# A change to a kernel

A Trainium2 kernel in raw Bass. Each change is traced through the code before it is run; then its result is given, and at the end why.

## The inputs

From the reference program:

~~~python
D_MODEL = 1024
BATCH = 1
SEQ = 512
DEPTH = 2
CHUNK = 64
Q_BLOCK = 128
EPS = 1e-6
MLA_HEADS = 6
MLA_Q_RANK = 256
MLA_KV_RANK = 128
MLA_NOPE = 64
MLA_ROPE = 32
MLA_V = 64
ROPE_THETA = 10000.0
DIFF_HEADS = 6
DIFF_QK = 32
DIFF_V = 2 * DIFF_QK
CH_HEADS = 4
CH_HD = 64
CH_LEFT = 8
CH_BAND = (CH_LEFT + 1) * CHUNK
REL_MAX = 256
N_REL = REL_MAX + CHUNK
MLA_WIDTH = MLA_HEADS * MLA_V
DIFF_WIDTH = DIFF_HEADS * DIFF_V
CH_WIDTH = CH_HEADS * CH_HD
MIX_WIDTH = MLA_WIDTH + DIFF_WIDTH + CH_WIDTH
IN_MLA = MLA_Q_RANK + MLA_KV_RANK + MLA_ROPE
IN_DIFF = 2 * DIFF_HEADS * 2 * DIFF_QK + DIFF_HEADS * DIFF_V
IN_CH = 3 * CH_WIDTH
IN_WIDTH = IN_MLA + IN_DIFF + IN_CH
D_FF = 2816
CONV_W = 3
DEPTH_2 = 1
N_HEADS_ATTN = 8
HEAD_DIM = 64
D_ATTN = N_HEADS_ATTN * HEAD_DIM
D_SSM = D_MODEL // 2
SSM_GROUP = 16
N_SSM_GROUPS = D_SSM // SSM_GROUP
SSM_STATE = 64
DT_MIN = 1e-3
DT_MAX = 1e-1
N_EXPERT_GROUPS = 4
EXPERTS_PER_GROUP = 8
TOP_K = 2
D_EXPERT = D_MODEL // 4
def setup_inputs(seed=0):
    out = dict(first_inputs(seed))
    for name, value in second_inputs(seed + 1).items():
        if name != "x":
            out[name + "_2"] = value
    return out
def setup_inputs(seed=0):
    import zlib
    import numpy as np
    out = dict(_drawn_inputs(seed))
    spreads = {}
    factors = {'mla_q_norm': 3.001,
     'mla_kv_norm': 2.957,
     'diff_norm': 3.172,
     'mla_out_norm': 2.887,
     'chunk_out_norm': 4.49,
     'norm_mix_g_2': 2.827,
     'q_norm_g_2': 7.855,
     'k_norm_g_2': 5.667,
     'ssm_A_re_2': 64.0,
     'ssm_B_im_2': 2.765,
     'ssm_C_re_2': 2.673,
     'b_router_group_2': 29.057,
     'b_router_expert_2': 8.0,
     'ssm_C_im_2': 2.835,
     'norm_ffn_g_2': 3.905}
    for name, (base, spread) in spreads.items():
        noise = np.random.default_rng([zlib.crc32(name.encode()), seed]).standard_normal(out[name].shape)
        drawn = base * np.exp(spread * noise) if base else spread * noise
        out[name] = __import__('jax').numpy.asarray(drawn.astype(out[name].dtype))
    for name, factor in factors.items():
        out[name] = (out[name] * factor).astype(out[name].dtype)
    return out
~~~

## The kernel

This version passes the check below. Parts that the changes do not touch are left out, as marked.

~~~python
import math
from contextlib import ExitStack
import concourse.bass as bass
from concourse import mybir
F32 = mybir.dt.float32
F32R = mybir.dt.float32r
I32 = mybir.dt.int32
ALU = mybir.AluOpType
ACT = mybir.ActivationFunctionType
AX_X = mybir.AxisListType.X
P = 128
T = 512
D = 1024
KD = D // P
NQ = T // P
LAYERS = 2
EPS = 1e-6
Q_RANK, KV_RANK, NOPE, ROPE, MLA_H, MLA_V = 256, 128, 64, 32, 6, 64
DIFF_H, DIFF_QK, DIFF_V = 6, 32, 64
CH_H, CH_HD, CHUNK, REL_MAX = 4, 64, 64, 256
D_FF = 2816
JF = D_FF // P
MLA_SCALE = (NOPE + ROPE) ** -0.5
DIFF_SCALE = DIFF_QK ** -0.5
CH_SCALE = CH_HD ** -0.5
# ... lines 26 to 28 left out
SLOT = 2 * KD * P
RING = 3
FEATURE_BLOCKS = 7
TOKEN_BLOCKS = 3
BLOCKS_PROJ = FEATURE_BLOCKS + TOKEN_BLOCKS
BLOCKS_MLA = 2
BLOCKS_OUT = 4
BLOCKS_FFN_IN = JF
BLOCKS_FFN_OUT = 2 * KD
BLOCK_MLA = BLOCKS_PROJ
BLOCK_OUT = BLOCK_MLA + BLOCKS_MLA
BLOCK_FFN_IN = BLOCK_OUT + BLOCKS_OUT
BLOCK_FFN_OUT = BLOCK_FFN_IN + BLOCKS_FFN_IN
LAYER_BLOCKS = BLOCK_FFN_OUT + BLOCKS_FFN_OUT
assert LAYER_BLOCKS % RING == 0
BODY = 2 * RING
SPLIT_FFN = BLOCKS_PROJ + BLOCKS_OUT
SPLIT_OUT = SPLIT_FFN + JF
SPLITS = SPLIT_OUT + BLOCKS_FFN_OUT
# ... lines 48 to 51 left out
PAR = {}
# ... lines 53 to 56 left out
    PAR[_name] = (_at, _at + _n)
    _at += _n
PAR_W = _at
CON = {}
# ... lines 61 to 81 left out
PAIR = 2 * NQ
PAIRS = HEADS // 2
assert all({PBLOCKS[t][0] for t in range(p * PAIR, p * PAIR + PAIR)} == {PBLOCKS[p * PAIR][0]} for p in range(PAIRS))
EXTRA_PROBS = 10
# ... lines 86 to 90 left out
VALUE_LAG = LAG + 2
# ... lines 92 to 101 left out
        pair, kc = divmod(t - VALUE_LAG - PAIR + 1, PAIR)
# ... lines 103 to 107 left out
def layer_outputs():
# ... lines 109 to 118 left out
    out += [(name, m) for m in range(KD) for name in ("ffn_half", "ffn_out")]
    return out
# ... lines 121 to 126 stand in the diff
    if n < FEATURE_BLOCKS:
# ... lines 128 to 150 left out
ST = SG * SN // P
# ... lines 152 to 160 left out
STEPS = NE // 2
# ... lines 162 to 189 left out
        pair, kc = divmod(t - VALUE_LAG2 - PAIR + 1, PAIR)
# ... lines 191 to 201 left out
    for pair in range(0, ST, 2):
# ... lines 203 to 217 left out
def done2(*name):
    return SECOND0 + PLACE2[name]
# ... lines 220 to 241 left out
def build(nc, a, out):
    with ExitStack() as ctx:
        def sb(name, shape, dt=F32):
            return ctx.enter_context(nc.sbuf_tensor(name, shape, dt))
        def sem(name):
            return ctx.enter_context(nc.semaphore(name))
# ... lines 248 to 256 left out
        par = sb("par", [P, PAR_W])
        con2 = sb("con2", [P, CON2_W])
        posc_i = sb("posc_i", [P, NQ], I32)
        posc = sb("posc", [P, NQ])
        lam = sb("lam", [P, 8])
        lamp = sb("lamp", [P, 2 * DIFF_QK])
        gdiff = sb("gdiff", [P, 3])
        rstd = sb("rstd", [P, 2, T])
# ... lines 265 to 269 left out
        rel = extra[:, 0:CH_H * T].rearrange("p (h t) -> p h t", h=CH_H)
        trig = extra[:, 4 * T:5 * T]
        pos_i = extra[:, 5 * T:6 * T].bitcast(I32)
        tmp = [extra[:, (2 + EXTRA_PROBS + n) * T:(3 + EXTRA_PROBS + n) * T] for n in range(4)]
# ... lines 274 to 279 left out
        work = sb("work", [P, 22 * 1024])
# ... lines 281 to 305 left out
        s5 = sb("s5", [P, 20, ST])
        s5r, s5cr, s5ci, s5nci, s5ang, s5sc, s5a, s5b, s5den, s5t = (
# ... lines 308 to 311 left out
        act_high = [act_high_first[:, n, :] for n in range(EARLY)] + [h_high[:, n, :] for n in range(KD)]
# ... lines 313 to 318 stand in the diff
        va = part(NQ * FH * FD).rearrange("p (c v) -> p c v", c=NQ)
        us = part(YT * T).rearrange("p (c t) -> p c t", c=YT)
# ... lines 321 to 359 left out
        bank = [ctx.enter_context(nc.psum_tensor(f"bank{b}", [P, T], F32)) for b in range(8)]
        def c(name, n=None):
            lo, hi = CON[name]
            return con[:, lo:hi] if n is None else con[:, lo + n:lo + n + 1]
        def c2(name, n=None):
            lo, hi = CON2[name]
            return con2[:, lo:hi] if n is None else con2[:, lo + n:lo + n + 1]
        def g(name, n):
# ... lines 368 to 375 stand in the diff
        trig_angle = sem("trig_angle")
        trig_sin = sem("trig_sin")
        tables = sem("tables")
        squares = sem("squares")
        logs = sem("logs")
        rstd_ready = sem("rstd_ready")
        normed = sem("normed")
# ... lines 383 to 391 left out
        lam_step = sem("lam_step")
        lam_exp = sem("lam_exp")
# ... lines 394 to 407 left out
        x_added = sem("x_added")
# ... lines 409 to 421 left out
        ffn_act = sem("ffn_act")
        layer_end = sem("layer_end")
        stored = sem("stored")
        s5_step = sem("s5_step")
        s5_act = sem("s5_act")
# ... lines 427 to 495 left out
        block = ctx.enter_context(nc.Block())
# ... lines 497 to 506 stand in the diff
                else:
# ... lines 508 to 517 stand in the diff
                    load(l, FEATURE_BLOCKS + n, a["w_token"][l * TOKEN_BLOCKS + n, :, 0:w])
                load(l, BLOCK_MLA, a["w_uq"][l])
# ... lines 520 to 604 left out
        def _(pe):
            order = []
            def finish(ins, *name):
                order.append(name)
                return ins.then_inc(pe_done, 1)
# ... lines 610 to 627 stand in the diff
                    return pe.matmul(dst, low[:, at], h_high[:, k, :], start=False, stop=k == KD - 1)
                def first_two(i, n0, slot, names, b0=0):
                    pe.wait_ge(w_split, l * SPLITS + (n0 + 1))
# ... lines 631 to 779 left out
                for m in range(KD):
                    if m >= 2:
                        pe.wait_ge(x_added, l * (2 * KD) + (KD + m - 1))
                    for b, name in enumerate(("ffn_half", "ffn_out")):
                        pe.wait_ge(w_split, l * SPLITS + (SPLIT_OUT + 2 * m + b + 1))
                        low = w_low[(BLOCK_FFN_OUT + 2 * m + b) % RING]
                        for k in range(JF // 2):
# ... lines 787 to 790 left out
                            dst = bank[4 + m % 2][:]
                            pe.matmul(dst, w_high[b][:, at], act_high[kk], start=kk == 0, stop=False)
                            pe.matmul(dst, w_high[b][:, at], act_low[:, kk, :], start=False, stop=False)
                            ins = pe.matmul(dst, low[:, at], act_high[kk], start=False, stop=kk == JF - 1)
# ... lines 795 to 802 stand in the diff
            for t in range(YT):
# ... lines 804 to 810 stand in the diff
            for k in range(KD):
# ... lines 812 to 943 left out
            for m in range(KD):
# ... lines 945 to 947 left out
                for k in range(KD):
                    if m == 0:
                        pe.wait_ge(mixed, k + 1)
# ... lines 951 to 957 stand in the diff
# ... lines 958 to 1195 left out
        def _(act):
            def root(i):
# ... lines 1198 to 1231 stand in the diff
                    elif t == 3:
                        act.wait_ge(roped, l * (MLA_H + 2) + 1)
                        act.activation(stat[:, 0, 0:1], c("eps"), ACT.Copy).then_inc(feature_out, 1)
# ... lines 1235 to 1237 left out
                    else:
                        scale = 1.0 if 7 <= t < 10 or t >= 12 else (c("diff_q", t - 4) if t < 7 else CH_SCALE)
                        dst = {4: 0, 5: 1, 6: 2, 7: 3, 8: 4, 9: 5, 10: 6, 11: 7, 12: 8, 13: 9}[t]
# ... lines 1241 to 1292 left out
                for n in range(5):
                    act.wait_ge(out_logs, l * 5 + (n + 1))
                    act.activation(orst[n][:], orst[n][:], ACT.Exp, scale=-0.5).then_inc(out_rstd, 1)
                split_high(BLOCKS_PROJ + 1, 1)
# ... lines 1297 to 1309 stand in the diff
                    for s in range(2):
                        act.wait_ge(pe_done, ready + s)
                        if free is not None:
                            act.wait_ge(ffn_act, free)
                        act.activation(conv[2 * par_ + s], bank[2 * par_ + s][:], ACT.Identity,
                                       scale=conv_g(2, s, j), bias=conv_g(3, s, j)).then_inc(conv_base, 1)
# ... lines 1316 to 1318 left out
                def conv_g(tap, s, j):
                    lo = PAR["conv_w"][0] + tap * 2 * JF + s * JF
# ... lines 1321 to 1348 left out
                act_high_parts(EARLY, EARLY + KD)
# ... lines 1350 to 1368 stand in the diff
            act.wait_ge(pe_done, done2("f", 0))
            act.activation(fg[0][0:FH, :], bank[4][0:FH, :], ACT.Identity, bias=c2("b_forget")[0:FH, :]).then_inc(f_out, 1)
            for t in range(8):
                act.wait_ge(pe_done, done2("q" if t < 4 else "k", t % 4))
# ... lines 1373 to 1412 left out
            for u in range(FH * NQ):
                nk = (u % NQ + 1) * P
                act.wait_ge(maxed2, u + 1)
                act.activation(probs2[:, u % PBUF2, 0:nk], probs2[:, u % PBUF2, 0:nk], ACT.Exp, bias=stat[:, 0, u:u + 1],
                               scale=-1.0, accum_out=rsum[:, u:u + 1]).then_inc(exped2, 1)
# ... lines 1418 to 1426 left out
                   .then_inc(expert_down_in[e], 16)
# ... lines 1428 to 1436 stand in the diff
            act.wait_ge(r_step, R_EXP)
            act.activation(rt[:, 5, :, 0:EG], rt[:, 5, :, 0:EG], ACT.Exp).then_inc(r_exp, 1)
            act.activation(rs[:, 4, :], rs[:, 3, :], ACT.Exp).then_inc(r_exp, 1)
# ... lines 1440 to 1459 left out
        def _(dve):
            step = [0]
            def chain(sem_, ins, base=0):
                step[0] += 1
                ins.then_inc(sem_, 1)
                dve.wait_ge(sem_, base + step[0])
            def normalise(i, dst, gain):
                dve.wait_ge(rstd_ready, i + 1)
# ... lines 1468 to 1475 stand in the diff
            C3 = TWO_PI - C1 - C2
            MAGIC = 1.5 * 2 ** 23
            made = [0]
            def s5_do(ins):
# ... lines 1480 to 1554 stand in the diff
                    mask_and_lower(n % RING, n % 2, block_words(n), l * SPLITS + (n + 1))
# ... lines 1556 to 1561 left out
                def normalise_and_split(norm, i, gain):
                    dve.wait_ge(rstd_ready, l * 2 + (norm + 1))
                    for k in range(KD + 1):
                        if k < KD:
                            dve.scalar_tensor_tensor(h[:, k, :], x[:, k, :], gain(k), rstd[:, 1, :], ALU.mult, ALU.mult)\
                               .then_inc(normed, 1)
# ... lines 1568 to 1576 stand in the diff
                dve.tensor_tensor(lam[:, 5:6], lam[:, 4:5], g("lam_init", 0), ALU.subtract).then_inc(lam_step, 1)
                lo = PAR["diff_norm"][0]
                dve.tensor_scalar(gdiff[:], par[:, lo:lo + 3], g("one_minus_lam_init", 0), None, ALU.mult).then_inc(lam_step, 1)
                dve.wait_ge(lam_step, l * 5 + 5)
                def rope(src, dst, scale, n):
# ... lines 1582 to 1585 left out
                    dve.scalar_tensor_tensor(rope_tmp[1][64:96, :], src[96:128, :], scale, trig[96:128, :], ALU.mult, ALU.mult)\
# ... lines 1587 to 1593 stand in the diff
                dve.wait_ge(roped, l * (MLA_H + 2) + 1)
# ... lines 1595 to 1600 stand in the diff
                    dve.scalar_tensor_tensor(cqkv[:, k, :], cqkv[:, k, :], gain, tmp[2 if k < 2 else 3][:], ALU.mult, ALU.mult)\
# ... lines 1602 to 1633 left out
                def biased_minimum(u):
                    kind, hd, m, i = MAPS[u]
                    nk = (i + 1) * P
                    dve.wait_ge(pe_done, done(l, "scores", u))
                    s = bank[SCORE_BANKS[u % NSB]][:, 0:nk]
# ... lines 1639 to 1644 stand in the diff
                    near, unit = {"mla": (mask_row[:, T - nk:T], -1.0), "diff": (dist[:, at:at + nk], SLOPES[hd]),
# ... lines 1646 to 1668 left out
                def split_w_out(b):
# ... lines 1670 to 1675 stand in the diff
                    dve.wait_ge(out_rstd, l * 5 + (n + 1))
# ... lines 1677 to 1685 left out
                for m in range(KD):
                    dve.wait_ge(pe_done, done(l, "w_out", m))
# ... lines 1688 to 1699 stand in the diff
                    lo = PAR["conv_w"][0] + tap * 2 * JF + s * JF
# ... lines 1701 to 1742 left out
                dve.wait_ge(pe_done, done(l, "ffn_in", JF - 1, 1))
                split_out(1)
                split_act(EARLY, EARLY + KD)
# ... lines 1746 to 1763 stand in the diff
            dve.tensor_tensor(fg[1][0:FH, :], fg[0][0:FH, :], fg[1][0:FH, :], ALU.max).then_inc(f_step, 1)
# ... lines 1765 to 1887 left out
            for m_ in range(KD):
# ... lines 1889 to 1891 left out
                dve.tensor_tensor(gates[:, m_, :], gates[:, m_, :], bank[m_ % 2][:], ALU.mult).then_inc(mix_step, 1)
                dve.wait_ge(mix_step, m_ + 1)
                dve.tensor_tensor(gates[:, m_, :], gates[:, m_, :], gates[:, KD + m_, :], ALU.add).then_inc(mixed, 1)
# ... lines 1895 to 1901 stand in the diff
                ins.then_inc(r_step, 1)
                dve.wait_ge(r_step, made[0])
# ... lines 1904 to 2026 left out
# ... lines 2027 to 2033 stand in the diff
# ... lines 2034 to 2041 left out
    L = LAYERS
# ... lines 2043 to 2055 left out
    put("inv_freq", np.tile(inv, P // half)[:, None])
    phase = np.zeros((P, 1), f)
    phase[64:96] = math.pi / 2
    put("phase", phase)
    sign = np.ones((P, 1), f)
# ... lines 2061 to 2069 left out
    par = np.zeros((L, P, PAR_W), f)
# ... lines 2071 to 2083 left out
    rel = arr("chunk_rel_bias")[:, :, np.clip(d, -(CHUNK - 1), REL_MAX) + CHUNK - 1]
# ... lines 2085 to 2094 left out
    a["w_feature"] = np.stack([tiles(w_in[l][:, feature[256 * n:256 * n + 256]], 256) for l in range(L) for n in range(FEATURE_BLOCKS)])
# ... lines 2096 to 2106 left out
    a["w_out"] = np.stack([tiles(w[:, 256 * n:256 * n + 256], 256) for w in arr("w_out") for n in range(BLOCKS_OUT)])
# ... lines 2108 to 2114 left out
    con2 = np.zeros((P, CON2_W), f)
# ... lines 2116 to 2157 left out
    def square(w, n_out):
        k = w.shape[0] // P
        t = w.reshape(k, P, -1, P).transpose(2, 1, 0, 3)
        t = t.reshape(-1, n_out, P, k, P).transpose(0, 2, 1, 3, 4)
        return list(t.reshape(t.shape[0], P, -1))
# ... lines 2163 to 2182 left out
~~~

## The check

Each version is built for the chip and then run in the instruction-level simulator with its race detector on. The run must end, and the outputs must be finite and agree with the reference within bounds. A version can fail by a data race, a semaphore race, a deadlock, NaN or inf, wrong values, a read of memory that it has not written, or a refusal by the build. The simulator fills memory that was never written with NaN and refuses most reads of bytes that still belong to an earlier tile. The race detector takes semaphore waits and drains, with what follows from them, as order. Queue order serves between TensorE's matmuls and transposes, except in the row-tile case below; on another engine it does not order a compute instruction's write after an earlier compute instruction's read, whatever the distance. It also counts as data races, when nothing orders them, two engines on one PSUM bank and 32-partition quadrant, reads included; two matmuls from different row tiles of one tiling mode into one bank and quadrant; and two Pool instructions in which different Q7 cores both read or both write the same 16 partitions, the cores being counted from each operand's start partition. A wait on an engine's compute instruction covers its earlier compute instructions. Most reads of SBUF or PSUM bytes last written under another tensor's name are refused, padding included.

## Change 1, to the kernel above

~~~diff
--- before.py
+++ after.py
@@ -121,6 +121,14 @@
 LAYER_OUT = layer_outputs()
 PER_LAYER = len(LAYER_OUT)
 PLACE = {name: n + 1 for n, name in enumerate(LAYER_OUT)}
+SQUARES_AT = (0, KD, 2 * KD, 3 * KD, 4 * KD, 6 * KD)
+SUMS_AT = (0, 0, KD - 2, 2 * (KD - 2), 3 * (KD - 2), 5 * (KD - 2))
+FINAL, FFN2 = 2 * LAYERS, 2 * LAYERS + 1
+X_PARTS = 4
+def squares_at(i, k, part=0):
+    return SQUARES_AT[i] + ((2 * k + part) if i == FINAL else k) + 1
+def sums_at(i, k, part=0):
+    return SUMS_AT[i] + ((2 * (k - 1) + part) if i == FINAL else k - 1) + 1
 def done(l, *name):
     return l * PER_LAYER + (PER_LAYER + PLACE[name])
 def last_use(n):
@@ -313,6 +321,15 @@
         act_high += [h_low[:, n, :] for n in range(KD)] + [act_high_last[:]]
         act_part = [work[:, (JF + 6 + n) * T:(JF + 7 + n) * T] for n in range(EARLY)] + [h_part[:, n, :] for n in range(KD)]
         act_part += [h[:, n, :] for n in range(KD)] + [conv[0]]
+        sum_tiles = [work[:, (JF + 1 + n) * T:(JF + 2 + n) * T] for n in range(5)]
+        table_tmp = [work[:, (41 + n) * T:(42 + n) * T] for n in range(3)]
+        both_gains = s5[:, 17, 0:KD]
+        def square_tiles(i, part=0):
+            if i == FFN2:
+                return h[:, 0, :], (h[:, 1, :], h[:, 2, :])
+            if part:
+                return rstd[:, 0, :], (sum_tiles[3], sum_tiles[4])
+            return sum_tiles[0], (sum_tiles[1], sum_tiles[2])
         used[0] = 0
         qa = part(FH * T).rearrange("p (h t) -> p h t", h=FH)
         ka = part(FH * T).rearrange("p (h t) -> p h t", h=FH)
@@ -368,8 +385,14 @@
             lo = PAR[name][0]
             return par[:, lo + n:lo + n + 1]
         pe_done = sem("pe_done")
-        x_in = sem("x_in")
+        x_in = [sem(f"x_in{n}") for n in range(X_PARTS)]
         con_in = sem("con_in")
+        con2_in = sem("con2_in")
+        rel_in = sem("rel_in")
+        summed = sem("summed")
+        final_log = sem("final_log")
+        final_act = sem("final_act")
+        final_step = sem("final_step")
         pos_in = sem("pos_in")
         par_in = sem("par_in")
         arrived = [sem(f"arrived{s}") for s in range(RING)]
@@ -497,10 +520,11 @@
         @block.sync
         def _(sp):
             sp.dma_start(con[:], a["con"]).then_inc(con_in, 16)
-            sp.dma_start(con2[:], a["con2"]).then_inc(con_in, 16)
             sp.dma_start(pos_i[:], a["pos"].to_broadcast([P, T])).then_inc(pos_in, 16)
             sp.dma_start(posc_i[:], a["posc"]).then_inc(pos_in, 16)
-            sp.dma_start(x[:], a["x"]).then_inc(x_in, 16)
+            for n in range(X_PARTS):
+                k = KD // X_PARTS
+                sp.dma_start(x[:, n * k:(n + 1) * k, :], a["x"][:, n * k:(n + 1) * k, :]).then_inc(x_in[n], 16)
             def load(l, n, src):
                 if n >= RING:
                     sp.wait_ge(pe_done, done(l, *last_use(n - RING)))
@@ -508,10 +532,15 @@
                     sp.wait_ge(pe_done, done(l, *last_use(n - RING + LAYER_BLOCKS)) - PER_LAYER)
                 sp.dma_start(ring[n % RING][:, 0:block_words(n)], src).then_inc(arrived[n % RING], 16)
             for l in range(LAYERS):
-                sp.wait_ge(layer_end, l + 1)
+                if l:
+                    sp.wait_ge(ffn_act, l * JF)
                 sp.dma_start(par[:], a["par"][l]).then_inc(par_in, 16)
-                sp.dma_start(rel[:], a["rel"][l]).then_inc(par_in, 16)
-                for n in range(FEATURE_BLOCKS):
+                for n in range(RING):
+                    load(l, n, a["w_feature"][l * FEATURE_BLOCKS + n])
+                if l == 0:
+                    sp.dma_start(con2[:], a["con2"]).then_inc(con2_in, 16)
+                sp.dma_start(rel[:], a["rel"][l]).then_inc(rel_in, 16)
+                for n in range(RING, FEATURE_BLOCKS):
                     load(l, n, a["w_feature"][l * FEATURE_BLOCKS + n])
                 for n in range(TOKEN_BLOCKS):
                     w = block_words(FEATURE_BLOCKS + n)
@@ -610,18 +639,22 @@
             def weights(l, n):
                 pe.wait_ge(arrived[n % RING], l * (LAYER_BLOCKS // RING * 16) + 16 * (n // RING + 1))
                 return ring[n % RING]
-            def norm_sum(i, dst, *name):
-                for k in range(KD):
-                    pe.wait_ge(squares, i * KD + (k + 1))
-                    ins = pe.matmul(dst[:], c("ones"), h[:, k, :], start=k == 0, stop=k == KD - 1)
-                if name:
-                    finish(ins, *name)
+            def norm_sum(i, dst, *name, part=0):
+                acc, pair = square_tiles(i, part)
+                pe.wait_ge(summed, sums_at(i, KD - 2, part))
+                pe.matmul(dst[:], c("ones"), acc, start=True, stop=False)
+                pe.wait_ge(squares, squares_at(i, KD - 1, part))
+                finish(pe.matmul(dst[:], c("ones"), pair[(KD - 1) % 2], start=False, stop=True), *name)
+            pe.sem_inc(pe_done, PER_LAYER)
+            pe.wait_ge(con_in, 16)
+            for l in range(LAYERS):
+                if l:
+                    norm_sum(l * 2, bank[7], "norm", 0)
                 else:
-                    ins.then_inc(pe_done, 1)
-            pe.sem_inc(pe_done, PER_LAYER)
-            pe.wait_ge(con_in, 32)
-            for l in range(LAYERS):
-                norm_sum(l * 2, bank[7], "norm", 0)
+                    for k in range(KD):
+                        pe.wait_ge(squares, squares_at(0, k))
+                        ins = pe.matmul(bank[7][:], c("ones"), h[:, k, :], start=k == 0, stop=k == KD - 1)
+                    finish(ins, "norm", 0)
                 def three(dst, high, low, at, k):
                     pe.matmul(dst, high[:, at], h_high[:, k, :], start=k == 0, stop=False)
                     pe.matmul(dst, high[:, at], h_low[:, k, :], start=False, stop=False)
@@ -795,8 +828,8 @@
                         finish(ins, name, m)
             assert order == LAYERS * LAYER_OUT
             del order[:]
-            norm_sum(2 * LAYERS, bank[7], "norm2", 0)
-            norm_sum(2 * LAYERS + 1, bank[7], "norm2", 1)
+            norm_sum(FINAL, bank[7], "norm2", 0)
+            norm_sum(FINAL, bank[6], "norm2", 1, part=1)
             def weights2(n):
                 pe.wait_ge(arrived[n % RING], RING0 + 16 * (n // RING + 1))
                 return ring[n % RING]
@@ -804,7 +837,7 @@
                 w = weights2(B2_U + t // 2)
                 for k in range(KD):
                     if t == 0:
-                        pe.wait_ge(normed, (2 * LAYERS + 1) * KD + k + 1)
+                        pe.wait_ge(normed, 2 * LAYERS * KD + k + 1)
                     ins = pe.matmul(bank[t][:], w[:, (k * 2 + t % 2) * P:(k * 2 + t % 2 + 1) * P], h[:, k, :],
                                     start=k == 0, stop=k == KD - 1)
                 finish(ins, "u", t)
@@ -951,7 +984,7 @@
                     ins = pe.matmul(bank[2 + m % 2][:], w[:, (k * 2 + m % 2) * P:(k * 2 + m % 2 + 1) * P], gates[:, k, :],
                                     start=k == 0, stop=k == KD - 1)
                 finish(ins, "w_out2", m)
-            norm_sum(2 * LAYERS + 2, bank[7], "norm2", 2)
+            norm_sum(FFN2, bank[7], "norm2", 2)
             for k in range(KD):
                 pe.wait_ge(normed, (2 * LAYERS + 2) * KD + k + 1)
                 for tc in range(NQ):
@@ -1198,34 +1231,43 @@
                 act.activation(rstd[:, 0, :], bank[7][:], ACT.Ln, scale=1.0 / D, bias=c("eps")).then_inc(logs, 1)
                 act.wait_ge(logs, i + 1)
                 act.activation(rstd[:, 1, :], rstd[:, 0, :], ACT.Exp, scale=-0.5).then_inc(rstd_ready, 1)
-            act.wait_ge(con_in, 32)
-            act.activation(s5[:, 15, :], c2("log_dt"), ACT.Exp).then_inc(s5_act, 1)
-            act.wait_ge(s5_step, 2)
-            act.activation(s5r, s5a[:, 0, :], ACT.Exp).then_inc(s5_act, 1)
-            act.wait_ge(s5_step, S5_ANGLE)
-            act.activation(s5sc, s5ang, ACT.Sin).then_inc(s5_act, 1)
-            act.wait_ge(trig_angle, 12)
-            act.activation(trig[:], tmp[0][:], ACT.Sin).then_inc(trig_sin, 1)
-            act.wait_ge(x_in, 16)
+            def square(i, k, part=0):
+                acc, pair = square_tiles(i, part)
+                if k >= 3:
+                    act.wait_ge(summed, sums_at(i, k - 2, part))
+                act.activation(pair[k % 2] if k else acc, x[:, k, :], ACT.Square, scale=c("final_norm", k) if part else 1.0)\
+                   .then_inc(squares, 1)
             act.preload_act_table_set("natural_log_exp_and_others")
+            act.wait_ge(con_in, 16)
+            for k in range(KD):
+                act.wait_ge(x_in[k * X_PARTS // KD], 16)
+                act.activation(h[:, k, :], x[:, k, :], ACT.Square).then_inc(squares, 1)
             for l in range(LAYERS):
-                for k in range(KD):
-                    if k == 0:
-                        act.wait_ge(layer_end, l + 1)
-                    act.activation(h[:, k, :], x[:, k, :], ACT.Square).then_inc(squares, 1)
                 def split_high(n, par_, words=SLOT):
                     act.wait_ge(w_lowered, n + (l * SPLITS + 1))
                     act.activation(w_high[par_][:, 0:words], w_part[par_][:, 0:words], ACT.Copy).then_inc(w_split, 1)
-                split_high(0, 0)
                 act.wait_ge(pe_done, done(l, "norm", 0))
                 root(l * 2)
-                act.wait_ge(lam_step, l * 5 + 2)
-                act.activation(lam[:, 2:4], lam[:, 0:2], ACT.Exp).then_inc(lam_exp, 1)
+                if l == 0:
+                    split_high(0, 0)
                 split_high(1, 1)
                 for k in range(KD):
                     act.wait_ge(h_lowered, l * (3 * KD) + (k + 1))
                     act.activation(h_high[:, k, :], h_part[:, k, :], ACT.Copy).then_inc(h_split, 1)
+                act.wait_ge(lam_step, l * 5 + 2)
+                act.activation(lam[:, 2:4], lam[:, 0:2], ACT.Exp).then_inc(lam_exp, 1)
+                if l == 0:
+                    act.wait_ge(con2_in, 16)
+                    act.activation(s5[:, 15, :], c2("log_dt"), ACT.Exp).then_inc(s5_act, 1)
                 for t in range(14):
+                    if l == 0 and t == 3:
+                        act.wait_ge(s5_step, 2)
+                        act.activation(s5r, s5a[:, 0, :], ACT.Exp).then_inc(s5_act, 1)
+                        act.wait_ge(s5_step, S5_ANGLE)
+                        act.activation(s5sc, s5ang, ACT.Sin).then_inc(s5_act, 1)
+                        act.wait_ge(trig_angle, 12)
+                        act.activation(trig[:], table_tmp[0][:], ACT.Sin).then_inc(trig_sin, 1)
+                        act.preload_act_table_set("natural_log_exp_and_others")
                     act.wait_ge(pe_done, done(l, "feature", t))
                     if t < 3:
                         act.activation(cqkv[:, t, :], bank[t % 4][:], ACT.Copy).then_inc(feature_out, 1)
@@ -1297,13 +1339,13 @@
                 for k in range(KD):
                     act.wait_ge(h_lowered, l * (3 * KD) + (KD + k + 1))
                     act.activation(h_high[:, k, :], h_part[:, k, :], ACT.Copy).then_inc(h_split, 1)
-                for b in range(2, BLOCKS_OUT):
-                    split_high(BLOCKS_PROJ + b, b % 2)
-                act.wait_ge(pe_done, done(l, "w_out", KD - 1))
-                for k in range(KD):
-                    act.wait_ge(x_added, l * (2 * KD) + (k + 1))
-                    act.activation(h[:, k, :], x[:, k, :], ACT.Square).then_inc(squares, 1)
-                split_high(SPLIT_FFN, 0)
+                for m in range(KD):
+                    if m % 2 and m // 2 + 2 < BLOCKS_OUT:
+                        split_high(BLOCKS_PROJ + m // 2 + 2, m // 2 % 2)
+                    act.wait_ge(x_added, l * (2 * KD) + (m + 1))
+                    square(l * 2 + 1, m)
+                    if m == 5:
+                        split_high(SPLIT_FFN, 0)
                 act.wait_ge(pe_done, done(l, "norm", 1))
                 root(l * 2 + 1)
                 def conv_tap(j, par_, ready, free):
@@ -1350,19 +1392,27 @@
                 silu(1, l * (2 * JF) + 2 * JF)
                 act_high_parts(EARLY + KD, JF)
                 act.preload_act_table_set("natural_log_exp_and_others")
-                for n in range(2, BLOCKS_FFN_OUT):
-                    split_high(SPLIT_OUT + n, n % 2, words)
-            def squares_of_x():
-                for k in range(KD):
-                    act.activation(h[:, k, :], x[:, k, :], ACT.Square).then_inc(squares, 1)
-            act.wait_ge(x_added, LAYERS * 2 * KD)
-            squares_of_x()
+                for m in range(KD):
+                    if m + 1 < KD:
+                        split_high(SPLIT_OUT + 2 * m + 2, 0, words)
+                        split_high(SPLIT_OUT + 2 * m + 3, 1, words)
+                    elif l + 1 < LAYERS:
+                        split_high(SPLITS, 0)
+                    act.wait_ge(x_added, l * (2 * KD) + (KD + m + 1))
+                    if l + 1 < LAYERS:
+                        square(l * 2 + 2, m)
+                    else:
+                        square(FINAL, m)
+                        square(FINAL, m, part=1)
             act.wait_ge(pe_done, done2("norm2", 0))
-            root(2 * LAYERS)
-            act.wait_ge(normed, (2 * LAYERS + 1) * KD)
-            squares_of_x()
-            act.wait_ge(pe_done, done2("norm2", 1))
-            root(2 * LAYERS + 1)
+            act.activation(sum_tiles[0], bank[7][:], ACT.Ln, scale=1.0 / D, bias=c("eps")).then_inc(final_log, 1)
+            act.wait_ge(final_log, 1)
+            act.activation(sum_tiles[1], sum_tiles[0], ACT.Exp, scale=-1.0).then_inc(final_act, 1)
+            act.activation(rstd[:, 1, :], sum_tiles[0], ACT.Exp, scale=-0.5).then_inc(final_act, 1)
+            act.wait_ge(final_step, 1)
+            act.activation(sum_tiles[1], sum_tiles[2], ACT.Ln, scale=1.0 / D, bias=c("eps")).then_inc(final_log, 1)
+            act.wait_ge(final_log, 2)
+            act.activation(sum_tiles[3], sum_tiles[1], ACT.Exp, scale=-0.5).then_inc(final_act, 1)
             for t in range(YT):
                 act.wait_ge(pe_done, done2("u", t))
                 act.activation(us[:, t, :], bank[t][:], ACT.Copy).then_inc(u_out, 1)
@@ -1428,9 +1478,9 @@
             act.wait_ge(pe_done, done2("pattn", KD - 1))
             for k in range(KD):
                 act.wait_ge(x_added2, k + 1)
-                act.activation(h[:, k, :], x[:, k, :], ACT.Square).then_inc(squares, 1)
+                square(FFN2, k)
             act.wait_ge(pe_done, done2("norm2", 2))
-            root(2 * LAYERS + 2)
+            root(2 * LAYERS)
             for n in range(2 * NQ):
                 act.wait_ge(pe_done, done2("ht", n))
                 act.activation(ht[n // 2][:, n % 2 * T:(n % 2 + 1) * T], bank[4 + n % 4][:], ACT.Copy).then_inc(turned_out, 1)
@@ -1468,8 +1518,14 @@
                 for k in range(KD):
                     dve.scalar_tensor_tensor(dst[:, k, :], x[:, k, :], gain(k), rstd[:, 1, :], ALU.mult, ALU.mult)\
                        .then_inc(normed, 1)
+            def add_square(i, k, part=0):
+                acc, pair = square_tiles(i, part)
+                dve.wait_ge(squares, squares_at(i, k, part))
+                if k >= 2:
+                    dve.wait_ge(summed, sums_at(i, k - 1, part))
+                dve.tensor_tensor(acc, acc, pair[k % 2], ALU.add).then_inc(summed, 1)
             dve.wait_ge(pos_in, 32)
-            dve.wait_ge(con_in, 32)
+            dve.wait_ge(con_in, 16)
             TWO_PI = 2 * math.pi
             C1 = 6.28125
             C2 = 0.0019350051879882812
@@ -1480,75 +1536,71 @@
                 made[0] += 1
                 ins.then_inc(s5_step, 1)
                 dve.wait_ge(s5_step, made[0])
-            dve.wait_ge(s5_act, 1)
-            th, thc = s5ang[:, 0, :], s5ang[:, 1, :]
-            s5_do(dve.tensor_tensor(th, c2("a_im"), s5[:, 15, :], ALU.mult))
-            s5_do(dve.tensor_tensor(s5a[:, 0, :], c2("a_re"), s5[:, 15, :], ALU.mult))
-            s5_do(dve.tensor_scalar(thc, th, 1.0 / TWO_PI, MAGIC, ALU.mult, ALU.add))
-            s5_do(dve.tensor_scalar(thc, thc, MAGIC, None, ALU.subtract))
+            def s5_angles():
+                dve.wait_ge(s5_act, 1)
+                th, thc = s5ang[:, 0, :], s5ang[:, 1, :]
+                s5_do(dve.tensor_tensor(th, c2("a_im"), s5[:, 15, :], ALU.mult))
+                s5_do(dve.tensor_tensor(s5a[:, 0, :], c2("a_re"), s5[:, 15, :], ALU.mult))
+                s5_do(dve.tensor_scalar(thc, th, 1.0 / TWO_PI, MAGIC, ALU.mult, ALU.add))
+                s5_do(dve.tensor_scalar(thc, thc, MAGIC, None, ALU.subtract))
+                for cc in (C1, C2, C3):
+                    s5_do(dve.scalar_tensor_tensor(th, thc, -cc, th, ALU.mult, ALU.add))
+                s5_do(dve.tensor_scalar(thc, th, math.pi / 2, None, ALU.add))
+                s5_do(dve.tensor_scalar(s5den, thc, math.pi, -TWO_PI, ALU.is_gt, ALU.mult))
+                s5_do(dve.tensor_tensor(thc, thc, s5den, ALU.add))
+                s5_do(dve.tensor_scalar(s5ang, s5ang, 3.1415925, -3.1415925, ALU.min, ALU.max))
+                assert made[0] == S5_ANGLE
+            dve.memset(lam[:, 6:7], 0.0).then_inc(layer_end, 1)
+            chain(trig_angle, dve.tensor_copy(table_tmp[1][:], pos_i[:]))
+            chain(trig_angle, dve.tensor_scalar(table_tmp[0][:], table_tmp[1][:], c("inv_freq"), None, ALU.mult))
+            chain(trig_angle, dve.tensor_scalar(table_tmp[2][:], table_tmp[0][:], 1.0 / TWO_PI, MAGIC, ALU.mult, ALU.add))
+            chain(trig_angle, dve.tensor_scalar(table_tmp[2][:], table_tmp[2][:], MAGIC, None, ALU.subtract))
             for cc in (C1, C2, C3):
-                s5_do(dve.scalar_tensor_tensor(th, thc, -cc, th, ALU.mult, ALU.add))
-            s5_do(dve.tensor_scalar(thc, th, math.pi / 2, None, ALU.add))
-            s5_do(dve.tensor_scalar(s5den, thc, math.pi, -TWO_PI, ALU.is_gt, ALU.mult))
-            s5_do(dve.tensor_tensor(thc, thc, s5den, ALU.add))
-            s5_do(dve.tensor_scalar(s5ang, s5ang, 3.1415925, -3.1415925, ALU.min, ALU.max))
-            assert made[0] == S5_ANGLE
-            chain(trig_angle, dve.tensor_copy(tmp[1][:], pos_i[:]))
-            chain(trig_angle, dve.tensor_scalar(tmp[0][:], tmp[1][:], c("inv_freq"), None, ALU.mult))
-            chain(trig_angle, dve.tensor_scalar(tmp[2][:], tmp[0][:], 1.0 / TWO_PI, MAGIC, ALU.mult, ALU.add))
-            chain(trig_angle, dve.tensor_scalar(tmp[2][:], tmp[2][:], MAGIC, None, ALU.subtract))
-            for cc in (C1, C2, C3):
-                chain(trig_angle, dve.scalar_tensor_tensor(tmp[0][:], tmp[2][:], -cc, tmp[0][:], ALU.mult, ALU.add))
-            chain(trig_angle, dve.tensor_scalar(tmp[0][:], tmp[0][:], c("phase"), None, ALU.add))
-            chain(trig_angle, dve.tensor_scalar(tmp[2][:], tmp[0][:], math.pi, -TWO_PI, ALU.is_gt, ALU.mult))
-            chain(trig_angle, dve.tensor_tensor(tmp[0][:], tmp[0][:], tmp[2][:], ALU.add))
-            chain(trig_angle, dve.tensor_scalar(tmp[0][:], tmp[0][:], 3.1415925, -3.1415925, ALU.min, ALU.max))
+                chain(trig_angle, dve.scalar_tensor_tensor(table_tmp[0][:], table_tmp[2][:], -cc, table_tmp[0][:], ALU.mult, ALU.add))
+            chain(trig_angle, dve.tensor_scalar(table_tmp[0][:], table_tmp[0][:], c("phase"), None, ALU.add))
+            chain(trig_angle, dve.tensor_scalar(table_tmp[2][:], table_tmp[0][:], math.pi, -TWO_PI, ALU.is_gt, ALU.mult))
+            chain(trig_angle, dve.tensor_tensor(table_tmp[0][:], table_tmp[0][:], table_tmp[2][:], ALU.add))
+            chain(trig_angle, dve.tensor_scalar(table_tmp[0][:], table_tmp[0][:], 3.1415925, -3.1415925, ALU.min, ALU.max))
             chain(trig_angle, dve.tensor_copy(posc[:], posc_i[:]))
-            dve.wait_ge(trig_sin, 1)
-            chain(tables, dve.tensor_scalar(trig[:], trig[:], c("sign"), None, ALU.mult), -12)
-            dve.memset(lam[:, 6:7], 0.0).then_inc(layer_end, 1)
-            at = 0
-            for i in range(NQ):
+            def signed_sines():
+                dve.wait_ge(trig_sin, 1)
+                chain(tables, dve.tensor_scalar(trig[:], trig[:], c("sign"), None, ALU.mult), -12)
+            def distances(i):
                 nk = (i + 1) * P
+                at = P * i * (i + 1) // 2
                 seg = dist[:, at:at + nk]
-                chain(tables, dve.tensor_scalar(seg, tmp[1][:, 0:nk], posc[:, i:i + 1], None, ALU.subtract), -12)
-                chain(tables, dve.tensor_scalar(tmp[2][:, 0:nk], seg, -1.0, None, ALU.mult), -12)
-                chain(tables, dve.tensor_tensor(seg, seg, tmp[2][:, 0:nk], ALU.max), -12)
+                chain(tables, dve.tensor_scalar(seg, table_tmp[1][:, 0:nk], posc[:, i:i + 1], None, ALU.subtract), -12)
+                chain(tables, dve.tensor_scalar(table_tmp[2][:, 0:nk], seg, -1.0, None, ALU.mult), -12)
+                chain(tables, dve.tensor_tensor(seg, seg, table_tmp[2][:, 0:nk], ALU.max), -12)
                 chain(tables, dve.memset(dist[0:CHUNK, at + nk - CHUNK:at + nk], -MASKED), -12)
-                at += nk
-            dve.wait_ge(s5_act, 3)
-            s5_do(dve.tensor_tensor(s5a[:, 0, :], s5r, s5sc[:, 1, :], ALU.mult))
-            s5_do(dve.tensor_scalar(s5a[:, 0, :], s5a[:, 0, :], -1.0, None, ALU.add))
-            s5_do(dve.tensor_tensor(s5a[:, 1, :], s5r, s5sc[:, 0, :], ALU.mult))
-            s5_do(dve.tensor_tensor(s5b[:, 0, :], c2("a_re"), c2("a_re"), ALU.mult))
-            s5_do(dve.tensor_tensor(s5b[:, 1, :], c2("a_im"), c2("a_im"), ALU.mult))
-            s5_do(dve.tensor_tensor(s5den, s5b[:, 0, :], s5b[:, 1, :], ALU.add))
-            s5_do(dve.reciprocal(s5den, s5den))
-            s5_do(dve.tensor_tensor(s5b[:, 0, :], s5a[:, 0, :], c2("a_re"), ALU.mult))
-            s5_do(dve.tensor_tensor(s5b[:, 1, :], s5a[:, 1, :], c2("a_im"), ALU.mult))
-            s5_do(dve.tensor_tensor(s5cr, s5b[:, 0, :], s5b[:, 1, :], ALU.add))
-            s5_do(dve.tensor_tensor(s5cr, s5cr, s5den, ALU.mult))
-            s5_do(dve.tensor_tensor(s5b[:, 0, :], s5a[:, 1, :], c2("a_re"), ALU.mult))
-            s5_do(dve.tensor_tensor(s5b[:, 1, :], s5a[:, 0, :], c2("a_im"), ALU.mult))
-            s5_do(dve.tensor_tensor(s5ci, s5b[:, 0, :], s5b[:, 1, :], ALU.subtract))
-            s5_do(dve.tensor_tensor(s5ci, s5ci, s5den, ALU.mult))
-            s5_do(dve.tensor_scalar(s5nci, s5ci, -1.0, None, ALU.mult))
-            assert made[0] == S5_STEPS
+            def s5_factors():
+                dve.wait_ge(s5_act, 3)
+                s5_do(dve.tensor_tensor(s5a[:, 0, :], s5r, s5sc[:, 1, :], ALU.mult))
+                s5_do(dve.tensor_scalar(s5a[:, 0, :], s5a[:, 0, :], -1.0, None, ALU.add))
+                s5_do(dve.tensor_tensor(s5a[:, 1, :], s5r, s5sc[:, 0, :], ALU.mult))
+                s5_do(dve.tensor_tensor(s5b[:, 0, :], c2("a_re"), c2("a_re"), ALU.mult))
+                s5_do(dve.tensor_tensor(s5b[:, 1, :], c2("a_im"), c2("a_im"), ALU.mult))
+                s5_do(dve.tensor_tensor(s5den, s5b[:, 0, :], s5b[:, 1, :], ALU.add))
+                s5_do(dve.reciprocal(s5den, s5den))
+                s5_do(dve.tensor_tensor(s5b[:, 0, :], s5a[:, 0, :], c2("a_re"), ALU.mult))
+                s5_do(dve.tensor_tensor(s5b[:, 1, :], s5a[:, 1, :], c2("a_im"), ALU.mult))
+                s5_do(dve.tensor_tensor(s5cr, s5b[:, 0, :], s5b[:, 1, :], ALU.add))
+                s5_do(dve.tensor_tensor(s5cr, s5cr, s5den, ALU.mult))
+                s5_do(dve.tensor_tensor(s5b[:, 0, :], s5a[:, 1, :], c2("a_re"), ALU.mult))
+                s5_do(dve.tensor_tensor(s5b[:, 1, :], s5a[:, 0, :], c2("a_im"), ALU.mult))
+                s5_do(dve.tensor_tensor(s5ci, s5b[:, 0, :], s5b[:, 1, :], ALU.subtract))
+                s5_do(dve.tensor_tensor(s5ci, s5ci, s5den, ALU.mult))
+                s5_do(dve.tensor_scalar(s5nci, s5ci, -1.0, None, ALU.mult))
+                s5_do(dve.tensor_tensor(both_gains, c("final_norm"), c2("mix_norm"), ALU.mult))
+                assert made[0] == S5_STEPS
             for l in range(LAYERS):
-                dve.wait_ge(par_in, l * 32 + 32)
-                lo = PAR["lam"][0]
-                lam4 = par[:, lo:lo + 4 * DIFF_QK].rearrange("p (a b d) -> p a b d", a=2, b=2)
-                dve.tensor_tensor(lamp[:].rearrange("p (a d) -> p a d", a=2), lam4[:, :, 0, :], lam4[:, :, 1, :], ALU.mult)\
-                   .then_inc(lam_step, 1)
-                dve.wait_ge(lam_step, l * 5 + 1)
-                dve.reduce_sum(lam[:, 0:2], lamp[:].rearrange("p (a d) -> p a d", a=2), AX_X).then_inc(lam_step, 1)
                 def mask_and_lower(slot, par_, words, count):
                     dve.tensor_scalar(w_part[par_][:, 0:words].bitcast(I32), ring[slot][:, 0:words].bitcast(I32), HIGH_BITS,
                                       None, ALU.bitwise_and).then_inc(w_masked, 1)
                     dve.wait_ge(w_masked, count)
                     dve.tensor_tensor(w_low[slot][:, 0:words], ring[slot][:, 0:words], w_part[par_][:, 0:words],
                                       ALU.subtract).then_inc(w_lowered, 1)
-                def split_proj(n):
+                def split_proj(n, l=l):
                     if n >= 2:
                         dve.wait_ge(pe_done, done(l, *last_use(n - 2)))
                     dve.wait_ge(arrived[n % RING], l * (LAYER_BLOCKS // RING * 16) + 16 * (n // RING + 1))
@@ -1568,9 +1620,18 @@
                         if k:
                             dve.wait_ge(normed, l * (2 * KD) + (norm * KD + k))
                             split_tile(i, k - 1)
-                split_proj(0)
+                if l == 0:
+                    split_proj(0)
                 split_proj(1)
+                dve.wait_ge(par_in, l * 16 + 16)
                 normalise_and_split(0, 0, lambda k: g("attn_norm", k))
+                lo = PAR["lam"][0]
+                lam4 = par[:, lo:lo + 4 * DIFF_QK].rearrange("p (a b d) -> p a b d", a=2, b=2)
+                dve.tensor_tensor(lamp[:].rearrange("p (a d) -> p a d", a=2), lam4[:, :, 0, :], lam4[:, :, 1, :], ALU.mult)\
+                   .then_inc(lam_step, 1)
+                dve.wait_ge(lam_step, l * 5 + 1)
+                dve.reduce_sum(lam[:, 0:2], lamp[:].rearrange("p (a d) -> p a d", a=2), AX_X).then_inc(lam_step, 1)
+                split_proj(2)
                 dve.wait_ge(lam_exp, l + 1)
                 dve.tensor_tensor(lam[:, 4:5], lam[:, 3:4], lam[:, 2:3], ALU.subtract).then_inc(lam_step, 1)
                 dve.wait_ge(lam_step, l * 5 + 3)
@@ -1587,7 +1648,9 @@
                        .then_inc(rope_step, 1)
                     dve.wait_ge(rope_step, l * (2 * (MLA_H + 1)) + 2 * (n + 1))
                     return dve.tensor_tensor(dst, rope_tmp[0][64:96, :], rope_tmp[1][64:96, :], ALU.add)
-                split_proj(2)
+                if l == 0:
+                    s5_angles()
+                    signed_sines()
                 dve.wait_ge(pe_done, done(l, "feature", 3))
                 rope(bank[3], km[64:96, 0, :], 1.0, 0).then_inc(roped, 1)
                 split_proj(3)
@@ -1595,6 +1658,11 @@
                 dve.tensor_copy(km[64:96, 1:MLA_H, :], km[64:96, 0:1, :].to_broadcast([32, MLA_H - 1, T])).then_inc(roped, 1)
                 for n in range(4, FEATURE_BLOCKS + 2):
                     split_proj(n)
+                    if l == 0 and n == 4:
+                        s5_factors()
+                    elif l == 0 and n < FEATURE_BLOCKS:
+                        distances(2 * n - 10)
+                        distances(2 * n - 9)
                 for k in range(3):
                     dve.wait_ge(mla_rstd, l * 2 + (1 if k < 2 else 2))
                     gain = g("q_norm", k) if k < 2 else g("kv_norm", 0)
@@ -1639,6 +1707,7 @@
                     dst = probs[u % PBUF][:, 0:nk]
                     if u == 0:
                         dve.wait_ge(mask_made, 2 * l + 2)
+                        dve.wait_ge(rel_in, l * 16 + 16)
                     if u >= PBUF:
                         dve.wait_ge(pe_done, done(l, "turn", PBLOCK_OF[u - PBUF]))
                     at = P * i * (i + 1) // 2
@@ -1670,6 +1739,11 @@
                     n = BLOCK_OUT + b
                     dve.wait_ge(arrived[n % RING], l * (LAYER_BLOCKS // RING * 16) + 16 * (n // RING + 1))
                     mask_and_lower(n % RING, b % 2, SLOT, l * SPLITS + (BLOCKS_PROJ + b + 1))
+                def split(j, jj):
+                    n = BLOCK_FFN_IN + jj
+                    dve.wait_ge(arrived[n % RING], l * (LAYER_BLOCKS // RING * 16)
+                                + (0 if isinstance(j, int) else r * (BODY // RING * 16)) + 16 * (n // RING + 1))
+                    mask_and_lower(n % RING, jj % 2, SLOT, j + (l * SPLITS + (SPLIT_FFN + 1)))
                 split_w_out(0)
                 split_w_out(1)
                 for n, (lo, hi) in enumerate(OUT_NORM_TILES):
@@ -1688,12 +1762,10 @@
                     if m % 2 and m // 2 + 2 < BLOCKS_OUT:
                         split_w_out(m // 2 + 2)
                     dve.tensor_tensor(x[:, m, :], x[:, m, :], bank[5 + m % 2][:], ALU.add).then_inc(x_added, 1)
-                def split(j, jj):
-                    n = BLOCK_FFN_IN + jj
-                    dve.wait_ge(arrived[n % RING], l * (LAYER_BLOCKS // RING * 16)
-                                + (0 if isinstance(j, int) else r * (BODY // RING * 16)) + 16 * (n // RING + 1))
-                    mask_and_lower(n % RING, jj % 2, SLOT, j + (l * SPLITS + (SPLIT_FFN + 1)))
-                split(0, 0)
+                    if m >= 2:
+                        add_square(l * 2 + 1, m - 1)
+                    if m == 5:
+                        split(0, 0)
                 split(1, 1)
                 normalise_and_split(1, 2, lambda k: g("ffn_norm", k))
                 def conv_g(tap, s, j):
@@ -1746,18 +1818,35 @@
                 conv_rest(JF - 1, JF - 1)
                 split_act(EARLY + KD, JF)
                 for m in range(KD):
+                    dve.wait_ge(pe_done, done(l, "ffn_half", m))
                     if m + 1 < KD:
-                        dve.wait_ge(pe_done, done(l, "ffn_half", m))
                         split_out(2 * m + 2)
+                    elif l + 1 < LAYERS:
+                        split_proj(0, l + 1)
                     dve.wait_ge(pe_done, done(l, "ffn_out", m))
                     if m + 1 < KD:
                         split_out(2 * m + 3)
-                    ins = dve.tensor_tensor(x[:, m, :], x[:, m, :], bank[4 + m % 2][:], ALU.add).then_inc(x_added, 1)
+                    dve.tensor_tensor(x[:, m, :], x[:, m, :], bank[4 + m % 2][:], ALU.add).then_inc(x_added, 1)
+                    if m >= 2:
+                        if l + 1 < LAYERS:
+                            add_square(l * 2 + 2, m - 1)
+                        else:
+                            add_square(FINAL, m - 1)
+                            add_square(FINAL, m - 1, part=1)
                 dve.wait_ge(x_added, l * (2 * KD) + 2 * KD)
                 dve.memset(lam[:, 7:8], 0.0).then_inc(layer_end, 1)
-            normalise(2 * LAYERS, x, lambda k: c("final_norm", k))
-            dve.wait_ge(normed, (2 * LAYERS + 1) * KD)
-            normalise(2 * LAYERS + 1, h, lambda k: c2("mix_norm", k))
+            dve.wait_ge(final_act, 2)
+            dve.wait_ge(pe_done, done2("norm2", 1))
+            dve.tensor_tensor(sum_tiles[2], bank[6][:], sum_tiles[1], ALU.mult).then_inc(final_step, 1)
+            dve.wait_ge(final_act, 3)
+            dve.tensor_tensor(rstd[:, 0, :], rstd[:, 1, :], sum_tiles[3], ALU.mult).then_inc(final_step, 1)
+            dve.wait_ge(final_step, 2)
+            for k in range(KD):
+                dve.scalar_tensor_tensor(h[:, k, :], x[:, k, :], both_gains[:, k:k + 1], rstd[:, 0, :], ALU.mult, ALU.mult)\
+                   .then_inc(normed, 1)
+            for k in range(KD):
+                dve.scalar_tensor_tensor(x[:, k, :], x[:, k, :], c("final_norm", k), rstd[:, 1, :], ALU.mult, ALU.mult)\
+                   .then_inc(normed, 1)
             dve.wait_ge(f_out, 1)
             dve.tensor_scalar(fg[1][0:FH, :], fg[0][0:FH, :], -1.0, None, ALU.mult).then_inc(f_step, 1)
             dve.wait_ge(f_step, 1)
@@ -1895,7 +1984,9 @@
             for m_ in range(KD):
                 dve.wait_ge(pe_done, done2("w_out2", m_))
                 dve.tensor_tensor(x[:, m_, :], x[:, m_, :], bank[2 + m_ % 2][:], ALU.add).then_inc(x_added2, 1)
-            normalise(2 * LAYERS + 2, h, lambda k: c2("ffn_norm", k))
+                if m_ >= 2:
+                    add_square(FFN2, m_ - 1)
+            normalise(2 * LAYERS, h, lambda k: c2("ffn_norm", k))
             made[0] = 1
             def r_do(ins):
                 made[0] += 1
@@ -2027,7 +2118,7 @@
 HEAD_EVAC2 = VALUE_LAG2 + PAIR + NQ
 YSTEPS = 4
 S5_ANGLE = 11
-S5_STEPS = 27
+S5_STEPS = 28
 R_EXP = 1 + 4 + 1 + 4 + 1 + 1 + 1 + 4 + 1 + 1 + 4 + 2
 def layout(inputs):
     import numpy as np
~~~

### Trace

1. The diff, in order.
- Counters: `SQUARES_AT` = 0, 8, 16, 24, 32, 48; `SUMS_AT` = 0, 0, 6, 12, 18, 30; FINAL = 4, FFN2 = 5.
- Buffers: `sum_tiles` = work tiles 23..27, `table_tmp` = 41..43, `both_gains` = s5[:,17,0:8].
- Semaphores: x_in split in four; con2_in, rel_in, summed and final_* are new.
- SP: x comes in parts, con2 later, and par/rel wait on ffn_act.
- PE: `norm_sum` takes two matmuls; FINAL uses banks 7 and 6.
- ACT: squares follow x_added, table work moves into the layer 0 feature loop, and the norms norm2 0 and norm2 1 are fused.
- DVE: `add_square` is added; s5, distances, split(0,0) and split_proj(0, l+1) move; one loop writes h, then one writes x.

2. Do the counts fit? For i=1, squares run 9..16. Adds take k=1..6, from `if m >= 2: add_square(..., m - 1)`, so summed runs 1..6. `norm_sum` waits summed 6 and squares 16, then reads acc and pair[1], which holds square 7. For i=2 the waits are summed 12 and squares 24. FINAL has 16 squares, 33..48, and 12 adds, 19..30; part 0 waits 29 and 47, part 1 waits 30 and 48. FFN2 starts at squares 49 and summed 31. The counts agree.

3. Are the pair tiles reused safely? Square 3 writes pair[1] after `act.wait_ge(summed, sums_at(i, 1))`, the add that read square 1. Square 7 waits on add 5. Add k waits on square k and, from k=2, on add k-1. Square 0 rewrites acc; where the earlier norm's PE matmul read it, ACT has waited on that pe_done. Closed among the norms' own uses of the tiles.

4. Can the w_out loop lock? At m=2 DVE publishes x_added 3, then needs square 1, which needs only x_added 2 and the split of block 2. DVE lowers that block at m=1, before its x add. At m=5 DVE adds x 5, then square 4, then split(0,0). ACT does square 5 and then `split_high(SPLIT_FFN, 0)`. w_part[0] and w_high[0] were last used by w_out 4 and 5, and DVE has waited on `done(l, "w_out", 5)`. Slot 16 % 3 = 1 last held block 13, read by outputs 2 and 3. No cycle appears.

5. The ffn_out loop: DVE at m=7 now does split_proj(0, l+1) after ffn_half 7, and ACT does split_high(SPLITS, 0). That expects w_lowered SPLITS+1, the next count after BLOCKS_FFN_OUT - 1. `if l == 0` omits the duplicate in layer 1. Counts hold.

6. Table work in layer 0: ACT at t==3 waits s5_step 2, then 11, then trig_angle 12. DVE reaches s5_angles after lam_exp, and ACT issued that Exp before the feature loop. S5 increments are 11 + 16 + 1 = 28, matching S5_STEPS. ACT's c2 read follows con2_in, and DVE's follows s5_act 1. Other occupants of work tiles 23..27 and 41..43 are in left-out lines; no finding can rest there.

7. Loads: x part k//2 is waited before square k. rel is waited before u == 0. par takes 16 per layer, matched by `l * 16 + 16`. For layer 1, par and rel wait on ffn_act 22, after the last activation of layer 0.

8. The fused end on ACT: Ln writes sum_tiles[0] after norm2 0. Exp writes sum_tiles[1], whose DVE reader was covered by PE's summed wait. Next, rstd[:,1] is written. DVE waits final_act 2 and norm2 1, then writes sum_tiles[2]; PE had finished reading it. ACT waits final_step 1 before rewriting sum_tiles[1], and then writes sum_tiles[3]. DVE waits final_act 3 and writes rstd[:,0], whose PE reader is done. Bank 7 and bank 6 are each read after the matching pe_done. The value is r·rsqrt(r²·mean((gx)²)+eps), which is the second norm.

9. Counts after the fusion: normed is 32 after the layers, h takes 33..40 and x takes 41..48. PE u waits 33.., and the router matmuls wait 49... root(4) waits logs 5, and only four roots preceded it. These agree.

10. Now the two DVE loops after `dve.wait_ge(final_step, 2)`. The first issues `scalar_tensor_tensor(h[:, k, :], x[:, k, :], both_gains...)` for k=0..7. The second issues `scalar_tensor_tensor(x[:, k, :], x[:, k, :], ...)`. For k=0, instruction 1 reads x[:,0,:] and instruction 9 writes it; for k=7, instruction 8 reads and instruction 16 writes. Is there any DVE wait between? The printed lines run from the end of one loop straight into `for k in range(KD):` of the next. Both only increment normed; neither waits.

11. Could something else order them? PE waits on normed 33..40 for u, but DVE does not wait on PE before instruction 9. The last DVE wait, final_step 2, precedes all the reads. The removed code had `dve.wait_ge(normed, (2 * LAYERS + 1) * KD)` between its two normalisations; that wait went with the block. By the check, queue order on VectorE does not order a write after an earlier read at any distance. The Trainium skill's Vector engine page likewise says the DRAIN between ops is not a data-visibility fence, and measures a same-engine dependency going wrong without a semaphore. The eight-instruction distance therefore gives no order, and the pair is unordered on every schedule.

12. Is the in-place operand itself at fault? No: each x instruction reads and writes the same elements within one instruction. The fault is with the h loop's reads alone.

13. Remaining: FFN2 squares use h[:,0..2]. ACT writes them after x_added2, whose adds follow w_out2 on PE. PE's u and projection matmuls are queued earlier, so their reads of h are covered. DVE normalise then writes h after root, which follows norm2 2. Closed.

14. Weighing: the counts, the tile rotation and the cross-engine waits hold where printed. The missing wait between the h loop's reads of x and the x loop's writes is certain and independent of hidden lines. Values would probably come out right, so the race detector would report first. Forecast: a data race on x.

Verdict before the run: it fails with a data race (chance of passing: 10 in 100).

### Result

The version passed the check. It also gave the right result on a Trainium2 chip.

## Why change 1 passed

A near version failed with a semaphore race:

~~~text
SemaphoreRace: Activation (I-9772) waits for semaphore $101 x_in >= 16, which can be met by SP (I-55) (incremented it to 16) and also by SP (I-58) (incremented it to 64): on hardware the wait may pass after either.
~~~

From that version to this one:

~~~diff
--- before.py
+++ after.py
@@ -386,5 +386,5 @@
             return par[:, lo + n:lo + n + 1]
         pe_done = sem("pe_done")
-        x_in = sem("x_in")
+        x_in = [sem(f"x_in{n}") for n in range(X_PARTS)]
         con_in = sem("con_in")
         con2_in = sem("con2_in")
@@ -525,5 +525,5 @@
             for n in range(X_PARTS):
                 k = KD // X_PARTS
-                sp.dma_start(x[:, n * k:(n + 1) * k, :], a["x"][:, n * k:(n + 1) * k, :]).then_inc(x_in, 16)
+                sp.dma_start(x[:, n * k:(n + 1) * k, :], a["x"][:, n * k:(n + 1) * k, :]).then_inc(x_in[n], 16)
             def load(l, n, src):
                 if n >= RING:
@@ -1241,5 +1241,5 @@
             act.wait_ge(con_in, 16)
             for k in range(KD):
-                act.wait_ge(x_in, 16 * (k * X_PARTS // KD + 1))
+                act.wait_ge(x_in[k * X_PARTS // KD], 16)
                 act.activation(h[:, k, :], x[:, k, :], ACT.Square).then_inc(squares, 1)
             for l in range(LAYERS):
~~~

The easiest place to break was the load of x, now four DMAs in flight at once. `x_in = [sem(f"x_in{n}") for n in range(X_PARTS)]` gives each part its own semaphore, which one DMA raises once to 16, and `act.wait_ge(x_in[k * X_PARTS // KD], 16)` waits for part k // 2 before square k.

The near version let all four DMAs raise one `x_in`, to 64 in total, and waited for 16, 32, 48 and 64. Its message says that the wait for 16 can be met by I-55 (to 16) and by I-58 (to 64). So the value does not say which part has landed. The rule is in the message, and the Trainium skill's DMA page gives the hardware reason: up to 16 engines finish separately, so two DMAs sharing a semaphore can satisfy a wait before the first has fully landed. It asks for one semaphore per in-flight slot.

The same care shows in `con2_in` and `rel_in`. `par_in` and `rel_in` are raised once per layer, and layer 1's DMAs are issued only after `sp.wait_ge(ffn_act, l * JF)`. The two `pos_in` loads share one semaphore safely, because DVE waits for their full sum, 32.

The trace in hindsight. The forecast was wrong. Steps 10 and 11 found no printed wait between the reads of `x[:, k, :]` in the h loop and the writes in the x loop. That is a true reading, and the stated check would call it a race. The simulator nevertheless reported none, and the chip's result was right. The check's wording and this result disagree. Why the detector accepts the pair is not shown.

Step 11 was false in its support. The Trainium skill's Vector page measures stale read-after-write, whereas this pair is a write after a read, eight instructions later. The same page says that one intervening DVE op removed even the measured stale read, and seven stand between this read and its write; that likely keeps the reads ahead of the write, though no run isolates it. Step 14's "certain" held for the missing wait, but not for the data race forecast from it.

Step 7 gave the split load one clause, "x part k//2 is waited before square k", and never asked who else could raise that semaphore. The printed `.then_inc(x_in[n], 16)` answers it.

To carry over. When one DMA is split into several in flight, check that each partial wait has its own semaphore. Do not use a measured VectorE read-after-write hazard as proof that a later write overtakes an earlier read.
